# A change to a kernel

A Trainium2 kernel in Tile for eight cores. Each change is traced through the code before it is run; then its result is given, and at the end why.

## The reference

~~~python
import jax, jax.numpy as jnp
from jax import lax
import numpy as np
D_MODEL = 1024
BATCH = 1
SEQ = 1024
DEPTH = 1
GRID_W = 64
CTX_LEN = 256
N_Q_HEADS = 8
N_KV_HEADS = 2
HEAD_DIM = 64
GROUP = N_Q_HEADS // N_KV_HEADS
ATTN_DIM = N_Q_HEADS * HEAD_DIM
KV_DIM = N_KV_HEADS * HEAD_DIM
CONV_DIM = D_MODEL - ATTN_DIM
MIX_DIM = ATTN_DIM + CONV_DIM
CONV_K = 3
OFF_K = ATTN_DIM
OFF_V = OFF_K + KV_DIM
OFF_B = OFF_V + KV_DIM
OFF_C = OFF_B + CONV_DIM
OFF_U = OFF_C + CONV_DIM
MIX_IN_DIM = OFF_U + CONV_DIM
D_FF = 2816
N_MOD = 9
ROPE_THETA = 10000.0
Q_BLOCK = 128
ATTN_SCALE = HEAD_DIM ** -0.5
EPS = 1e-6
kernel_name = "hybrid_dit_attn_shortconv_macaron"
def rmsnorm(x, g):
    x32 = x.astype(jnp.float32)
    y = x32 * lax.rsqrt(jnp.mean(x32 * x32, axis=-1, keepdims=True) + EPS)
    return (y * g.astype(jnp.float32)).astype(x.dtype)
def modulate(h, shift, scale):
    return h * (1 + scale) + shift
def swiglu(h, w_in, w_out):
    gate, up = jnp.split(h @ w_in, 2, axis=-1)
    return (jax.nn.silu(gate) * up) @ w_out
def axial_rope_tables(n_tokens):
    rows = n_tokens // GRID_W
    row = jnp.repeat(jnp.arange(rows, dtype=jnp.float32), GRID_W)
    col = jnp.tile(jnp.arange(GRID_W, dtype=jnp.float32), rows)
    n_freq = HEAD_DIM // 4
    inv = ROPE_THETA ** (-jnp.arange(n_freq, dtype=jnp.float32) / n_freq)
    ang = jnp.concatenate([row[:, None] * inv, col[:, None] * inv], axis=-1)
    return jnp.cos(ang)[:, None, :], jnp.sin(ang)[:, None, :]
def apply_rope(x, cos, sin):
    xr = x.astype(jnp.float32).reshape(x.shape[:-1] + (HEAD_DIM // 2, 2))
    x0, x1 = xr[..., 0], xr[..., 1]
    out = jnp.stack([x0 * cos - x1 * sin, x0 * sin + x1 * cos], axis=-1)
    return out.reshape(x.shape).astype(x.dtype)
def gqa_softmax(q, k, v):
    s = jnp.einsum('bqkgd,bskd->bkgqs', q, k, preferred_element_type=jnp.float32) * ATTN_SCALE
    p = jax.nn.softmax(s, axis=-1).astype(v.dtype)
    return jnp.einsum('bkgqs,bskd->bqkgd', p, v)
def latent_attention(q, k, v, kc, vc):
    b, s = q.shape[:2]
    nb = s // Q_BLOCK
    k_all = jnp.concatenate([kc, k], axis=1)
    v_all = jnp.concatenate([vc, v], axis=1)
    qb = q.reshape(b, nb, Q_BLOCK, N_KV_HEADS, GROUP, HEAD_DIM).transpose(1, 0, 2, 3, 4, 5)
    o = lax.map(lambda qi: gqa_softmax(qi, k_all, v_all), qb)
    return o.transpose(1, 0, 2, 3, 4, 5).reshape(b, s, ATTN_DIM)
def context_attention(q, kc, vc):
    b, l = q.shape[:2]
    o = gqa_softmax(q.reshape(b, l, N_KV_HEADS, GROUP, HEAD_DIM), kc, vc)
    return o.reshape(b, l, ATTN_DIM)
def short_conv3(u, w):
    up = jnp.pad(u, ((0, 0), (1, 1), (0, 0)))
    return up[:, :-2] * w[0] + up[:, 1:-1] * w[1] + up[:, 2:] * w[2]
def split_heads(p, q_norm, k_norm):
    b, l = p.shape[:2]
    q = rmsnorm(p[..., :OFF_K].reshape(b, l, N_Q_HEADS, HEAD_DIM), q_norm)
    k = rmsnorm(p[..., OFF_K:OFF_V].reshape(b, l, N_KV_HEADS, HEAD_DIM), k_norm)
    v = p[..., OFF_V:OFF_B].reshape(b, l, N_KV_HEADS, HEAD_DIM)
    gb, gc, u = p[..., OFF_B:OFF_C], p[..., OFF_C:OFF_U], p[..., OFF_U:]
    return q, k, v, gb, gc, u
def setup_float32(seed: int = 0) -> dict:
    key = jax.random.key(0)
    ks = jax.random.split(key, 24)
    f32 = jnp.float32
    nrm = lambda k, shape, s: jax.random.normal(k, shape, f32) * s
    gain = lambda k, shape: 1.0 + 0.05 * jax.random.normal(k, shape, f32)
    return {
        "x": nrm(ks[0], (BATCH, SEQ, D_MODEL), 1.0),
        "c": nrm(ks[1], (BATCH, D_MODEL), 1.0),
        "ctx": nrm(ks[2], (BATCH, CTX_LEN, D_MODEL), 1.0),
        "c_ctx": nrm(ks[3], (D_MODEL,), 1.0),
        "w_ada": nrm(ks[4], (DEPTH, D_MODEL, N_MOD * D_MODEL), 0.5 * D_MODEL ** -0.5),
        "b_ada": nrm(ks[5], (DEPTH, N_MOD * D_MODEL), 0.02),
        "norm_ffn1": gain(ks[6], (DEPTH, D_MODEL)),
        "w_ffn1_in": nrm(ks[7], (DEPTH, D_MODEL, 2 * D_FF), D_MODEL ** -0.5),
        "w_ffn1_out": nrm(ks[8], (DEPTH, D_FF, D_MODEL), D_FF ** -0.5),
        "norm_mix": gain(ks[9], (DEPTH, D_MODEL)),
        "w_mix_in": nrm(ks[10], (DEPTH, D_MODEL, MIX_IN_DIM), D_MODEL ** -0.5),
        "q_norm": gain(ks[11], (DEPTH, HEAD_DIM)),
        "k_norm": gain(ks[12], (DEPTH, HEAD_DIM)),
        "conv_w": nrm(ks[13], (DEPTH, CONV_K, CONV_DIM), CONV_K ** -0.5),
        "attn_out_norm": gain(ks[14], (DEPTH, ATTN_DIM)),
        "conv_out_norm": gain(ks[15], (DEPTH, CONV_DIM)),
        "w_mix_out": nrm(ks[16], (DEPTH, MIX_DIM, D_MODEL), MIX_DIM ** -0.5),
        "norm_ffn2": gain(ks[17], (DEPTH, D_MODEL)),
        "w_ffn2_in": nrm(ks[18], (DEPTH, D_MODEL, 2 * D_FF), D_MODEL ** -0.5),
        "w_ffn2_out": nrm(ks[19], (DEPTH, D_FF, D_MODEL), D_FF ** -0.5),
        "final_norm": gain(ks[20], (D_MODEL,)),
    }
def reference_float32(x, c, ctx, c_ctx, w_ada, b_ada, norm_ffn1, w_ffn1_in, w_ffn1_out,
              norm_mix, w_mix_in, q_norm, k_norm, conv_w, attn_out_norm, conv_out_norm,
              w_mix_out, norm_ffn2, w_ffn2_in, w_ffn2_out, final_norm):
    b, s, d = x.shape
    cos, sin = axial_rope_tables(s)
    for l in range(DEPTH):
        update_ctx = l < DEPTH - 1
        m = (jax.nn.silu(c) @ w_ada[l] + b_ada[l]).reshape(b, 1, N_MOD, d)
        mc = (jax.nn.silu(c_ctx) @ w_ada[l] + b_ada[l]).reshape(1, 1, N_MOD, d)
        x = x + 0.5 * m[:, :, 2] * swiglu(modulate(rmsnorm(x, norm_ffn1[l]), m[:, :, 0], m[:, :, 1]),
                                          w_ffn1_in[l], w_ffn1_out[l])
        ctx = ctx + 0.5 * mc[:, :, 2] * swiglu(modulate(rmsnorm(ctx, norm_ffn1[l]), mc[:, :, 0], mc[:, :, 1]),
                                               w_ffn1_in[l], w_ffn1_out[l])
        px = modulate(rmsnorm(x, norm_mix[l]), m[:, :, 3], m[:, :, 4]) @ w_mix_in[l]
        pc = modulate(rmsnorm(ctx, norm_mix[l]), mc[:, :, 3], mc[:, :, 4]) @ w_mix_in[l]
        q, k, v, gb, gc, u = split_heads(px, q_norm[l], k_norm[l])
        qc, kc, vc, gbc, gcc, uc = split_heads(pc, q_norm[l], k_norm[l])
        a = latent_attention(apply_rope(q, cos, sin), apply_rope(k, cos, sin), v, kc, vc)
        sc = gb * short_conv3(gc * u, conv_w[l])
        mix = jnp.concatenate([rmsnorm(a, attn_out_norm[l]), rmsnorm(sc, conv_out_norm[l])], axis=-1)
        x = x + m[:, :, 5] * (mix @ w_mix_out[l])
        if update_ctx:
            ac = context_attention(qc, kc, vc)
            scc = gbc * short_conv3(gcc * uc, conv_w[l])
            mixc = jnp.concatenate([rmsnorm(ac, attn_out_norm[l]), rmsnorm(scc, conv_out_norm[l])], axis=-1)
            ctx = ctx + mc[:, :, 5] * (mixc @ w_mix_out[l])
            ctx = ctx + 0.5 * mc[:, :, 8] * swiglu(modulate(rmsnorm(ctx, norm_ffn2[l]), mc[:, :, 6], mc[:, :, 7]),
                                                   w_ffn2_in[l], w_ffn2_out[l])
        x = x + 0.5 * m[:, :, 8] * swiglu(modulate(rmsnorm(x, norm_ffn2[l]), m[:, :, 6], m[:, :, 7]),
                                          w_ffn2_in[l], w_ffn2_out[l])
    return rmsnorm(x, final_norm)
_drawn_inputs = setup_float32
def setup_float32(seed=0):
    import zlib
    import numpy as np
    out = dict(_drawn_inputs(seed))
    spreads = {}
    factors = {'ctx': 3.343,
     'norm_ffn1': 7.09,
     'norm_mix': 3.115,
     'q_norm': 8.0,
     'k_norm': 8.0,
     'attn_out_norm': 26.546,
     'conv_out_norm': 24.854,
     'norm_ffn2': 7.902}
    for name, (base, spread) in spreads.items():
        noise = np.random.default_rng([zlib.crc32(name.encode()), seed]).standard_normal(out[name].shape)
        drawn = base * np.exp(spread * noise) if base else spread * noise
        out[name] = __import__('jax').numpy.asarray(drawn.astype(out[name].dtype))
    for name, factor in factors.items():
        out[name] = (out[name] * factor).astype(out[name].dtype)
    return out
def setup_inputs():
    return {k: jnp.asarray(v).astype(jnp.bfloat16) for k, v in setup_float32(0).items()}
def reference(**inputs):
    out = reference_float32(**{k: v.astype(jnp.float32) for k, v in inputs.items()})
    return jax.tree.map(lambda v: v.astype(jnp.bfloat16), out)
~~~

## The kernel

This version passes the check below. Parts that the changes do not touch are left out, as marked.

~~~python
import numpy as np
import ml_dtypes
from concourse import mybir, bass
from concourse.libnrt import (
    PhysicalAddress,
    get_dma_mask_from_physical,
    logical_to_physical_core_id,
)
BF = mybir.dt.bfloat16
F16 = mybir.dt.float16
F32 = mybir.dt.float32
AF = mybir.ActivationFunctionType
ALU = mybir.AluOpType
AX = mybir.AxisListType.X
POOL = mybir.EngineType.Pool
EPS = 1e-6
IB = [(0, 2), (2, 5), (5, 8), (8, 11)]
SEND_AFTER = {3: (0, 4), 7: (4, 8), 9: (8, 10), 10: (10, 11)}
def input_shard_spec():
    return {"x": (None, ("core_a", "core_b"), None), "ctx": (None, ("core_a", "core_b"), None)}
def _tables():
    eye = np.eye(128, dtype=np.float32)
# ... lines 23 to 41 left out
def kernel(tc, ins, outs):
    nc = tc.nc
    V, S, P, T = nc.vector, nc.scalar, nc.gpsimd, nc.tensor
    G = [list(range(8))]
# ... lines 46 to 55 left out
    ORDERED = {mybir.EngineType.PE, mybir.EngineType.Activation, mybir.EngineType.DVE}
    def arms(n, peer):
        for arm in tc.SwitchCoreId([POOL], n=n):
            lg = arm.logical
            rank = lg % 8
            dst = peer(rank)
            if n == 128:
                pd = arm.pa.phys ^ 1
            else:
                pd = logical_to_physical_core_id(
                    (lg % 128) - rank + dst, arm.node_id_4, trn_type="TRN2"
                )
            pa = PhysicalAddress.from_phys(pd)
            mask = get_dma_mask_from_physical(arm.pa.phys % 128, pd)
            yield rank, arm.pa.rid, pa.pnc, mask
# ... lines 71 to 74 left out
    ):
        def ps(dt=F32, tag="ps"):
            return pp.tile([128, 512 if dt == F32 else 1024], dt, name=tag, tag=tag, bufs=6 if tag == "ps" else 2)
        bulks = []
        def load(out, in_, depth=3):
            d = nc.sync.dma_start(out=out, in_=in_)
            if len(bulks) >= depth:
                tc.add_manual_dep(
                    d.ins, bulks[-depth].ins.name,
                    mybir.DependencyInfo(mybir.DependencyClass.Sync, mybir.DependencyReason.DATA),
                    reason="pace",
                )
            bulks.append(d)
            return d
        adaA = cp.tile([128, 8, 4], F32, name="adaA")
        adaB = cp.tile([128, 8, 14], F32, name="adaB")
        recv1 = cp.tile([128, 11, 160], F16, name="recv1")
        KAB = cp.tile([128, 2, 8, 160], F16, name="KAB")
        KA, KB = KAB[:, 0], KAB[:, 1]
        vall = cp.tile([128, 8, 160], F16, name="vall")
        edges = cp.tile([128, 10, 8], F16, name="edges")
        h2r = recv1[:].rearrange("p a c -> p (a c)")[:, 0:1024].rearrange("p (t c) -> p t c", t=8)
        recv2 = KAB[:].rearrange("p a r c -> p (a r c)")[:, 0:1408].rearrange("p (t c) -> p t c", t=11)
        warm = cp.tile([128, 512], F16, name="warm", tag="gu")
# ... lines 99 to 104 left out
        ct = cp.tile([16, 128], BF, name="ct")
        nc.sync.dma_start(out=ct[0:8], in_=ins["c"].rearrange("o (t p) -> (o t) p", p=128))
        nc.sync.dma_start(out=ct[8:16], in_=ins["c_ctx"].rearrange("(t p) -> t p", p=128))
        cbf = cp.tile([128, 480], BF, name="cbf")
        S.dma_start(out=cbf[:], in_=dbf[:, :])
        idb, blk = cbf[:, 0:128], cbf[:, 256:384]
        xeo = cp.tile([128, 2, 1024], BF, name="xeo", tag="wgc")
        xce = cp.tile([64, 1024], BF, name="xce", tag="xc")
        xd, cd = ins["x"][0], ins["ctx"][0]
        S.dma_start(out=xeo[:, 0], in_=xd[0:128, :])
        S.dma_start(out=xeo[:, 1], in_=xd[128:256, :])
        S.dma_start(out=xce[:], in_=cd[:, :])
        prm0 = cp.tile([24, 128], BF, name="prm0")
        S.dma_start(out=prm0[0:16], in_=ins["b_ada"][:, 0:2048].rearrange("o (t p) -> (o t) p", p=128))
        S.dma_start(out=prm0[16:24], in_=ins["norm_ffn1"].rearrange("o (t p) -> (o t) p", p=128))
        c16 = cp.tile([128, 256], F16, name="c16")
        V.tensor_copy(c16[:], cbf[:, 0:256])
        idf, perm = c16[:, 0:128], c16[:, 128:256]
        sel16 = cp.tile([64, 64], F16, name="sel16")
        V.tensor_copy(sel16[:], cbf[0:64, bass.ds(jv * 32 + 384, 64)])
        selb = cp.tile([64, 32], BF, name="selb")
        V.tensor_copy(selb[:], cbf[0:64, bass.ds(jv * 32 + 384, 32)])
        prm = cp.tile([94, 128], BF, name="prm")
        def pin(inst, other, sync):
            tc.add_manual_dep(
                inst.ins, other.ins.name,
                mybir.DependencyInfo(
                    mybir.DependencyClass.Sync if sync else mybir.DependencyClass.NoSync, mybir.DependencyReason.DATA
                ),
                reason="order",
            )
            return inst
        def load_prm(behind):
            def ld(**kw):
                pin(P.dma_start(**kw), behind, True)
# ... lines 140 to 143 left out
            ld(
                out=prm[72:76].rearrange("t (h d) -> t h d", h=2),
                in_=ins["attn_out_norm"].rearrange("o (h t d) -> (o t) h d", h=2, d=64),
            )
            ld(out=prm[80:92], in_=ins["conv_w"][0].rearrange("w (t p) -> (w t) p", p=128))
            for r0, nm in ((92, "q_norm"), (93, "k_norm")):
                for hh in range(2):
                    ld(out=prm[r0:r0 + 1, hh * 64:hh * 64 + 64], in_=ins[nm][:, :])
        wada = ins["w_ada"][0].rearrange("(k p) f -> p k f", p=128)
        wA = cp.tile([128, 8, 256], BF, name="wA", tag="wkv")
        load(wA[:], wada[:, :, bass.ds(pid * 256, 256)])
        def load_win(w, depth):
            wv = w[0].rearrange("(k p) (h s n) -> p k h s n", p=128, h=2, s=2)
            tiles, todo = [], []
            for b, (a, e) in enumerate(IB):
                wt = cp.tile([128, 8, 2, (e - a) * 128], BF, name=f"win{b}", tag=f"win{b}")
                for kh in range(2):
                    for h in range(2):
                        todo.append((
                            wt[:, kh * 4:kh * 4 + 4, h, :],
                            wv[:, kh * 4:kh * 4 + 4, h, bass.ds(j, 1), a * 128:e * 128],
                        ))
                tiles.append(wt)
            def go(lo, hi, behind=None):
                for o, i in todo[lo:hi]:
                    d = load(o, i, depth)
                    if behind is not None:
                        pin(d, behind, True)
                        behind = None
            return tiles, go
        def load_wout(w, depth):
            wv = w[0].rearrange("(s k p) n -> p s k n", p=128, s=2)
            tiles = {}
            for ch in range(2):
                for half in range(2):
                    wt = cp.tile([128, 11, 512], BF, name=f"wo{half}{ch}", tag=f"wo{half}{ch}")
                    for a, e in ((0, 3), (3, 6), (6, 9), (9, 11)):
                        load(
                            wt[:, a:e, :],
                            wv[:, bass.ds(j if half == 0 else jo, 1), a:e, ch * 512:ch * 512 + 512],
                            depth,
                        )
                    tiles[half, ch] = wt
            return tiles
        win1, go1 = load_win(ins["w_ffn1_in"], 3)
        go1(0, 2)
        csx = cp.tile([128, 2, 128], F32, name="csx", tag="csx")
        onesb = cp.tile([128, 128], BF, name="onesb")
        V.memset(onesb[:], 1.0)
        onesh = cp.tile([128, 128], F16, name="onesh")
        V.memset(onesh[:], 1.0)
        c1 = cp.tile([128, 1], F32, name="c1")
        V.memset(c1[:], 1.0)
        ceps = cp.tile([128, 1], F32, name="ceps")
        V.memset(ceps[:], EPS)
        def rsq(out, in_, scale):
            S.activation(out, in_, AF.Ln, bias=ceps[0:out.shape[0]], scale=scale)
            S.activation(out, out, AF.Exp, scale=-0.5)
        def warmup(n):
            pw = ps()
            for _ in range(n):
                T.matmul(pw[:], warm[:, 0:128], warm[:], start=True, stop=True)
# ... lines 206 to 209 left out
        ) as cc:
            sems = list(cc.sems)
            def bcast(dst, src, pat):
                sem = sems.pop(0)
                inc = cc.remote_dma_broadcast_einops(dst, src, remote_sem=sem, repeat=pat)
                cc.wait_inc(sem, inc, acquire=[dst])
            def pair_send(dst, src):
                sem = sems.pop(0)
                for rank, rid, pnc, mask in arms(128, lambda r: r ^ 1):
                    cc.remote_dma(dst, src, remote_sem=sem, pid=pnc, routing_id=rid, dma_engine_mask=mask)
                cc.wait_inc(sem, 16, acquire=[dst])
            m = cp.tile([128, 72, 2], F32, name="m")
            def addb(lo, hi, src, b):
                V.tensor_tensor(
                    out=m[:, lo:hi, :], in0=src, in1=b.unsqueeze(2).to_broadcast([128, hi - lo, 2]), op=ALU.add,
                )
            def gains(chunk, norm, nm):
                g = cp.tile([128, 8, 2], F32, name=nm)
                V.scalar_tensor_tensor(
                    out=g[:], in0=m[:, chunk * 8:chunk * 8 + 8, :], scalar=1.0,
                    in1=norm.unsqueeze(2).to_broadcast([128, 8, 2]), op0=ALU.add, op1=ALU.mult,
                )
                return g
            xsel = cp.tile([128, 1024], BF, name="xsel", tag="xo")
            hbuf = cp.tile([128, 2816], F16, name="h", tag="h")
            h = hbuf[:, 0:2560].rearrange("p (t a c) -> p t a c", t=8, a=2)
            with tc.manual_schedule(engines=ORDERED):
# ... lines 237 to 239 left out
                se = cp.tile([128, 16], F32, name="se")
                S.activation(se[:], pc[:, 0:16], AF.Exp, scale=-1.0)
                V.tensor_scalar(se[:], se[:], 1e30, 1e30, op0=ALU.min, op1=ALU.min)
                ss = cp.tile([128, 2], F32, name="ss")
                ssc = cp.tile([64, 1], F32, name="ssc")
                j1 = wk.tile([128, 1024], F16, name="j1", tag="junk", bufs=1)
                j2 = wk.tile([128, 1024], F16, name="j2", tag="sg")
# ... lines 247 to 250 left out
                sc = cp.tile([128, 16], F16, name="sc")
# ... lines 252 to 255 left out
                for nm, jj in (("o", jv), ("p", jvo)):
                    xh = cp.tile([128, 1024], F16, name="xn" + nm, tag="xn" + nm)
# ... lines 258 to 266 left out
                sA = cp.tile([128, 4], F32, name="sA")
                sAc = V.tensor_copy(sA[:], pa[:, 0:4])
                bcast(adaA[:], sA[:], "R p f -> S p R f")
                xh = cp.tile([64, 1024], F16, name="xnc", tag="xnc")
# ... lines 271 to 286 left out
                pr0 = cp.tile([128, 24], F32, name="pr0")
# ... lines 288 to 293 left out
                EV = "x0 c0 x1 c1 c2 c3 x4 x5", "x2 x3 c4 c5 x6 c6 x7 c7"
                for step in range(8):
                    for eng in range(2):
# ... lines 297 to 304 left out
                        if eng == 0:
                            hv = V.tensor_scalar(dst, src, gs1[:, t, v:v + 1], m[:, t, v:v + 1], op0=ALU.mult, op1=ALU.add)
                        else:
                            S.activation(dst, src, AF.Identity, bias=m[:, t, v:v + 1], scale=gs1[:, t, v:v + 1])
            pin(V.tensor_copy(xsel[:].unsqueeze(1), xeo[:, bass.ds(jv, 1)]), hv, False)
            load_prm(hv)
            wB0 = cp.tile([128, 8, 512], BF, name="wB0", tag="wgb")
            wB1 = cp.tile([128, 8, 512], BF, name="wB1", tag="wu")
            load(wB0[:], wada[:, :, bass.ds(pid * 896 + 2048, 512)])
            load(wB1[:, :, 0:384], wada[:, :, bass.ds(pid * 896 + 2560, 384)])
            wout1 = load_wout(ins["w_ffn1_out"], 3)
            wmv = ins["w_mix_in"][0].rearrange("(k p) f -> p k f", p=128)
            wmx = {}
            for nm, c0, n in (("wkv", 512, 256), ("wq", 0, 512), ("wgc", 1280, 512), ("wu", 1792, 512), ("wgb", 768, 512)):
                wt = cp.tile([128, 8, n], BF, name=nm + "t", tag=nm)
                for kh in range(n // 256):
                    kk = 8 // (n // 256)
                    load(wt[:, kh * kk:kh * kk + kk], wmv[:, kh * kk:kh * kk + kk, c0:c0 + n])
                wmx[nm] = wt
            wmo = ins["w_mix_out"][0]
            wmot = cp.tile([128, 8, 1024], BF, name="wmot", tag="wmo")
# ... lines 326 to 331 left out
            def gated(g, u, n, hid_out):
                e = wk.tile([128, 320], F32, name="sg", tag="sg")
                S.activation(e[:, 0:n], g[:, 0:n], AF.Exp, scale=-1.0)
                V.tensor_scalar(e[:, 0:n], e[:, 0:n], 1e30, 1e30, op0=ALU.min, op1=ALU.min)
                S.activation(e[:, 0:n], e[:, 0:n], AF.Ln, bias=c1[:])
                S.activation(e[:, 0:n], e[:, 0:n], AF.Exp, scale=-1.0)
                V.tensor_tensor(out=e[:, 0:n], in0=e[:, 0:n], in1=g[:, 0:n], op=ALU.mult)
                return V.tensor_tensor(
                    out=hid_out, in0=e[:, 0:n].rearrange("p (a c) -> p a c", a=2),
                    in1=u[:, 0:n].rearrange("p (a c) -> p a c", a=2), op=ALU.mult,
                )
            sB = cp.tile([128, 14], F32, name="sB")
            xT = cp.tile([128, 8, 160], BF, name="xT", tag="xT")
            def ada_rest():
                pb_ = ps(tag="acc")
                for i in range(7):
                    w_, c0 = (wB0, i * 128) if i < 4 else (wB1, (i - 4) * 128)
                    for k in range(8):
                        T.matmul(pb_[:, 2 * i:2 * i + 2], w_[:, k, c0:c0 + 128], scv[:, k, :], start=(k == 0), stop=(k == 7))
                V.tensor_copy(sB[:], pb_[:, 0:14])
                bcast(adaB[:], sB[:], "R p f -> S p R f")
            def x_transposed():
                pb, pbc = ps(BF, "acc"), ps(tag="acc")
                for t in range(8):
                    T.transpose(pb[:, t * 128:t * 128 + 128], xsel[:, t * 128:t * 128 + 128], idb)
                    T.matmul(pbc[:, t * 32:t * 32 + 32], xce[:, t * 128:t * 128 + 128], selb[:], start=True, stop=True)
                V.tensor_copy(xT[:, :, 0:128], pb[:].rearrange("p (t c) -> p t c", t=8))
                V.tensor_copy(xT[:, :, 128:160], pbc[:, 0:256].rearrange("p (t c) -> p t c", t=8))
            hid = cp.tile([128, 2, 11, 160], F16, name="hid", tag="hid")
# ... lines 361 to 378 left out
            pr = cp.tile([128, 94], F32, name="pr")
# ... lines 380 to 383 left out
            gate1 = cp.tile([128, 8, 2], F32, name="gate1")
            V.tensor_scalar(gate1[:], m[:, 16:24, :], 0.5, None, op0=ALU.mult)
            gq, gk = pr[:, 92:93], pr[:, 93:94]
            cosq = cp.tile([128, 128], F16, name="cosq")
            sinq = cp.tile([128, 128], F16, name="sinq")
            gq8 = cp.tile([128, 1], F32, name="gq8")
# ... lines 390 to 392 left out
            cosk = cp.tile([128, 160], F16, name="cosk")
            sink = cp.tile([128, 160], F16, name="sink")
# ... lines 395 to 399 left out
            permq = cp.tile([128, 128], F16, name="permq")
            permk = cp.tile([128, 128], F16, name="permk")
            V.tensor_scalar(permq[:], perm, gq8[:], None, op0=ALU.mult)
            V.tensor_scalar(permk[:], perm, gk, None, op0=ALU.mult)
            qAB = cp.tile([128, 2, 512], F16, name="qAB", tag="xp")
# ... lines 405 to 407 left out
            nbx = cp.tile([128, 4, 65], BF, name="nbx")
            P.memset(nbx[:], 0.0)
            x1 = cp.tile([128, 8, 160], F32, name="x1", tag="x1")
            mid = cp.tile([128, 2816], F16, name="mid", tag="h")
# ... lines 412 to 416 left out
            for ch in range(2):
# ... lines 418 to 426 left out
                for q in range(4):
# ... lines 428 to 433 left out
                    sq = wk.tile([128, 160], BF, name="sq1", tag="sq1")
                    S.activation(sq[:], x1[:, t, :], AF.Square)
                    T.matmul(ss1[:, 0:160], onesb[:], sq[:], start=(t == 0), stop=(t == 7))
                    E = V if t == 7 else P
# ... lines 438 to 440 left out
            with tc.manual_schedule(engines=ORDERED | {POOL}):
                vaug = cp.tile([128, 10, 2, 128], F16, name="vaug", tag="hid")
                P.memset(vaug[:], 1.0)
                r1h = cp.tile([128, 160], F16, name="r1h")
                r1f = wk.tile([128, 160], F32, name="r1f", tag="tm")
                S.activation(r1f[:], ss1[:, 0:160], AF.Ln, bias=ceps[:], scale=1.0 / 1024)
                S.activation(r1h[:], r1f[:], AF.Exp, scale=-0.5)
                hm = cp.tile([128, 8, 160], F16, name="hm", tag="xT")
# ... lines 449 to 459 left out
                def zero(bank):
                    T.matmul(bank[:], zl, zb[32:64], start=True, stop=False, skip_group_check=True)
                def busy(n):
                    pw = ps()
                    for _ in range(n):
                        T.matmul(pw[:], idf, zb, start=True, stop=True)
# ... lines 466 to 475 left out
                def proj(w, p_, t0, t1):
                    for t in range(t0, t1):
                        for k in range(8):
                            T.matmul(p_[:, t * 128:t * 128 + 128], w[:, k, t * 128:t * 128 + 128], hm[:, k, 0:128], start=(k == 0), stop=(k == 7))
                ks = cp.tile([128, 160], F16, name="ks")
                vs = cp.tile([128, 160], F16, name="vs")
                kxb = wk.tile([128, 160], F16, name="kxb", bufs=1)
                ksq = wk.tile([128, 160], BF, name="ksq", tag="sq1")
                krr = wk.tile([128, 160], F32, name="krr", tag="tm")
                kt1 = wk.tile([128, 160], F32, name="kt1", tag="sg")
                kt2 = wk.tile([128, 160], F32, name="kt2", tag="sg")
# ... lines 487 to 499 left out
                qxb = wk.tile([128, 512], F16, name="qxb", tag="pT", bufs=3)
                qsq = wk.tile([128, 512], BF, name="qsq", tag="pT", bufs=3)
                win2, go2 = load_win(ins["w_ffn2_in"], 3)
                qrf = wk.tile([128, 512], F32, name="qrf", tag="sg")
                qrr = wk.tile([128, 512], F16, name="qrr", tag="pT", bufs=3)
                qt1 = wk.tile([128, 512], F16, name="qt1", tag="junk", bufs=1)
                qt2 = wk.tile([128, 512], F16, name="qt2", tag="sg")
# ... lines 507 to 510 left out
                wout2 = load_wout(ins["w_ffn2_out"], 3)
                P.tensor_tensor(out=f4(qt1[:]), in0=f4(qxb[:]), in1=bc4(cosq), op=ALU.mult)
                bcast(vall[:], vs[:], "R p f -> S p R f")
                gcp = ps()
                proj(wgc, gcp, 0, 2)
                qss, qpm = ps(), ps()
                T.matmul(qpm[:], permq[:], qxb[:], start=True, stop=True)
                T.matmul(qss[:], blk, qsq[:], start=True, stop=True)
                S.activation(qrf[:], qss[:], AF.Ln, bias=ceps[:], scale=1.0)
                S.activation(qrr[:], qrf[:], AF.Exp, scale=-0.5)
                V.tensor_tensor(out=f4(qt2[:]), in0=f4(qpm[:]), in1=bc4(sinq), op=ALU.mult)
                proj(wgc, gcp, 2, 4)
                gcs = wk.tile([128, 512], F16, name="gcs", tag="pT", bufs=3)
# ... lines 524 to 536 left out
                us = wk.tile([128, 512], F16, name="us", tag="pT", bufs=3)
                S.copy(us[:], up[:])
                gu = cp.tile([128, 4, 130], F16, name="gu", tag="gu")
# ... lines 540 to 543 left out
                es = cp.tile([128, 4, 2], F16, name="es")
                P.tensor_copy(es[:], gu[:, :, 1:129:127])
                bcast(edges[:, 1:9, :], es[:].rearrange("p t c -> p (t c)"), "R p f -> S p R f")
                gbs = cp.tile([128, 512], F16, name="gbs", tag="csx")
# ... lines 548 to 552 left out
                mx = cp.tile([128, 4, 2, 3], F32, name="mx")
                aT = cp.tile([128, 4, 128], F32, name="aT", tag="xnc")
                ag = cp.tile([128, 4, 128], F16, name="ag", tag="xc")
                asq = cp.tile([128, 4, 128], BF, name="asq", tag="xo")
                CH = ((0, 512), (512, 1024), (1024, 1280))
                P1 = [(kv, c) for c in range(3) for kv in range(2)]
                def score(n):
                    t, i = divmod(n, 6)
                    kv, c = P1[i]
                    a, e = CH[c]
                    sp = ps()
                    T.matmul(sp[:, 0:e - a], qf[kv][:, t * 128:t * 128 + 128], Kf[kv][:, a:e], start=True, stop=True)
                    V.reduce_max(mx[:, t, kv, c:c + 1], sp[:, 0:e - a], axis=AX)
                    if i == 5:
                        maxrow(t)
                def maxrow(t):
                    V.tensor_reduce(nbx[:, t, 0:1], mx[:, t, 1, :], axis=AX, op=ALU.max, negate=True)
                    V.tensor_reduce(nbx[:, t, 64:65], mx[:, t, 0, :], axis=AX, op=ALU.max, negate=True)
                def rows(t):
                    rp = ps()
                    T.matmul(rp[0:65, 0:128], nbx[:, t, :], idb, start=True, stop=True)
                    cq = slice(t * 128, t * 128 + 128)
                    S.copy(qA[64:65, cq], rp[64:65, 0:128])
                    S.copy(qB[0:1, cq], rp[0:1, 0:128])
                def vtrans(b):
                    pv = ps(F16)
                    for i in range(5):
                        kt = b * 5 + i
                        T.transpose(pv[:, i * 128:i * 128 + 128], vflat[:, kt * 128:kt * 128 + 128], idf)
                    S.copy(vaug[:, b * 5:b * 5 + 5, :, 0:64], pv[:, 0:640].rearrange("p (i g c) -> p i g c", i=5, g=2))
# ... lines 583 to 597 left out
                def conv_edges():
                    V.tensor_copy(gu[:, :, 0:1], ev[:, bass.ds(pidv, 1), :, 1:2].rearrange("p r t c -> p (r t) c"))
                    V.tensor_copy(gu[:, :, 129:130], ev[:, bass.ds(pidv + 2, 1), :, 0:1].rearrange("p r t c -> p (r t) c"))
                scx = cp.tile([128, 4, 128], F32, name="scx", tag="xnp")
                scn = cp.tile([128, 4, 128], F16, name="scn")
                def conv():
                    cv = ps()
                    for t in range(4):
                        for w in range(3):
                            T.matmul(cv[:, t * 128:t * 128 + 128], dcv[:, 4 * w + t], gu[:, t, w:w + 128], start=(w == 0), stop=(w == 2))
                    V.tensor_tensor(out=scx[:].rearrange("p t c -> p (t c)"), in0=cv[:], in1=gbs[:], op=ALU.mult)
                def conv_square():
                    sq = wk.tile([128, 512], BF, name="csq", tag="sg")
                    S.activation(sq[:], scx[:].rearrange("p t c -> p (t c)"), AF.Square)
                    return sq
                def conv_norm(sq):
                    sp = ps()
                    for t in range(4):
                        T.matmul(sp[:, 0:128], onesb[:], sq[:, t * 128:t * 128 + 128], start=(t == 0), stop=(t == 3))
                    rr = wk.tile([128, 128], F32, name="crr", tag="tm")
                    rsq(rr[:], sp[:, 0:128], 1.0 / 512)
                    for t in range(4):
                        P.tensor_scalar(scx[:, t], scx[:, t], pr[:, 76 + t:77 + t], None, op0=ALU.mult)
                    P.tensor_tensor(out=scn[:], in0=scx[:], in1=rr[:].unsqueeze(1).to_broadcast([128, 4, 128]), op=ALU.mult)
                accs = {}
                lis = {}
                def finish_l(t):
                    acc = accs[t]
                    li = wk.tile([64, 256], F32, name="li", tag="li", bufs=1)
                    if t == 3:
                        V.reciprocal(li[:], acc[64:128, 0:256])
                    else:
                        S.activation(li[:], acc[64:128, 0:256], AF.Ln)
                        S.activation(li[:], li[:], AF.Exp, scale=-1.0)
                    lis[t] = li
# ... lines 633 to 645 left out
                ptx = wk.tile([128, 2, 512], F16, name="ptx", tag="junk", bufs=1)
                pts = {}
                def st_(n):
                    t, g = divmod(n, 5)
                    st = ps()
                    for b in range(4):
                        kv, kt = divmod(g * 4 + b, 10)
                        T.matmul(
                            st[:, b * 128:b * 128 + 128], Kf[kv][:, kt * 128:kt * 128 + 128],
                            qf[kv][:, t * 128:t * 128 + 128], start=True, stop=True,
                        )
                    pt_ = ptx[:, n % 2] if n % 4 > 1 else wk.tile([128, 512], F16, name="pT", tag="pT", bufs=3)[:]
                    S.activation(pt_, st[:], AF.Exp)
                    pts[n] = pt_
                def pv_(n):
                    t, g = divmod(n, 5)
                    if g == 0:
                        accs[t] = ps(tag="acc")
                    for b in range(4):
                        kv, kt = divmod(g * 4 + b, 10)
                        T.matmul(
                            accs[t][:, kv * 128:kv * 128 + 128], vaug[:, kt, kv, :], pts[n][:, b * 128:b * 128 + 128],
                            start=(kt == 0), stop=(kt == 9),
                        )
                    if g == 4:
                        finish_l(t)
# ... lines 672 to 698 left out
                def mixout(src, w, last):
                    for t in range(8):
                        for k in range(4):
                            T.matmul(
                                yb[t // 4][:, (t % 4) * 128:(t % 4) * 128 + 128], w[:, k, t * 128:t * 128 + 128], src[:, k],
                                start=False, stop=(last and k == 3), skip_group_check=True,
                            )
# ... lines 706 to 709 left out
                raf = wk.tile([128, 128], F32, name="raf", tag="tm")
                ra = wk.tile([128, 128], F16, name="ra")
                S.activation(raf[:], ssa[:, 0:128], AF.Ln, bias=ceps[:], scale=1.0 / 512)
                S.activation(ra[:], raf[:], AF.Exp, scale=-0.5)
                an = cp.tile([128, 4, 128], F16, name="an", tag="gu")
# ... lines 715 to 719 left out
                x2 = cp.tile([128, 8, 128], F32, name="x2", tag="wkv")
                x2g = cp.tile([128, 8, 128], F16, name="x2g", tag="xp")
                ss2 = ps(tag="acc")
                for t in range(8):
# ... lines 724 to 727 left out
                    sq = wk.tile([128, 160], BF, name="sq1", tag="sq1")
# ... lines 729 to 735 left out
                r2f = wk.tile([128, 128], F32, name="r2f", tag="tm")
                r2h = wk.tile([128, 128], F16, name="r2h", tag="ra")
                S.activation(r2f[:], ss2[:, 0:128], AF.Ln, bias=ceps[:], scale=1.0 / 1024)
                S.activation(r2h[:], r2f[:], AF.Exp, scale=-0.5)
                h2 = cp.tile([128, 8, 128], F16, name="h2", tag="xno")
                for t in range(0, 8, 4):
                    for q in range(t, t + 4, 2):
                        V.tensor_tensor(
                            out=h2[:, q:q + 2], in0=x2g[:, q:q + 2], in1=r2h[:].unsqueeze(1).to_broadcast([128, 2, 128]), op=ALU.mult
                        )
                        V.tensor_scalar(h2[:, q], h2[:, q], m[:, 48 + q, 0:1], None, op0=ALU.add)
                        S.activation(h2[:, q + 1], h2[:, q + 1], AF.Identity, bias=m[:, 49 + q, 0:1])
                    pair_send(h2r[:, t:t + 4, :], h2[:, t:t + 4, :])
            hid2 = cp.tile([128, 2, 11, 128], F16, name="hid2", tag="wu")
            gus = {}
            finA = cp.tile([128, 8, 512], F16, name="finA", tag="wgb")
            finB = cp.tile([128, 8, 512], F16, name="finB", tag="wgc")
            def f2in(b, i, half):
                if half == 0:
                    gus[i] = ps(), ps()
                cols = slice((i - IB[b][0]) * 128, (i - IB[b][0]) * 128 + 128)
                src = (h2, h2r)[half]
                for h_ in range(2):
                    for k in range(8):
                        T.matmul(
                            gus[i][h_][:, half * 128:half * 128 + 128], win2[b][:, k, h_, cols], src[:, k],
                            start=(k == 0), stop=(k == 7),
                        )
            def token_major():
                x2h = cp.tile([128, 8, 128], F16, name="x2h", tag="xc")
                P.tensor_copy(x2h[:], x2[:])
                xt2 = cp.tile([128, 1024], F16, name="xt2", tag="xnp")
                pb = ps(F16, "acc")
                for t in range(8):
                    T.transpose(pb[:, t * 128:t * 128 + 128], x2h[:, t], idf)
                S.copy(xt2[:], pb[:])
                m8 = cp.tile([128, 1024], F32, name="m8", tag="wq")
                for b in range(2):
                    pm = ps(tag="acc")
                    for t in range(4):
                        dg = wk.tile([128, 128], F16, name="dg")
                        V.tensor_scalar(dg[:], idf, m[:, 64 + b * 4 + t, 0:1], 0.5, op0=ALU.mult, op1=ALU.mult)
                        T.matmul(pm[:, t * 128:t * 128 + 128], onesh[:], dg[:], start=True, stop=True)
                    S.copy(m8[:, b * 512:b * 512 + 512], pm[:])
                return xt2, m8
            for b, (a, e) in enumerate(IB):
                for i in range(a, e):
                    if i == 0:
                        f2in(0, 0, 0)
                        f2in(0, 1, 0)
                    if i > 1:
                        f2in(b, i, 0)
                    f2in(b, i, 1)
                    done = gated(*gus[i], 256, hid2[:, :, i, :])
                    if i in SEND_AFTER:
                        s, t = SEND_AFTER[i]
# ... lines 792 to 794 left out
                    if i in (3, 7):
                        pin(P.memset((finA if i == 3 else finB)[:], 0.0), done, True)
        r3s = cp.tile([128, 8, 2], F32, name="r3s")
        P.memset(r3s[:], 0.0)
        fnB = cp.tile([128, 1024], BF, name="fnB", tag="xo")
        nc.sync.dma_start(out=fnB[:], in_=ins["final_norm"][:].partition_broadcast(128))
        x3 = cp.tile([128, 1024], F32, name="x3", tag="wkv")
        xf = cp.tile([128, 1024], F16, name="xf", tag="xno")
        s3 = cp.tile([128, 3], F32, name="s3")
        r3 = cp.tile([128, 2], F32, name="r3")
        V.memset(r3[:], 1.0)
        part = cp.tile([128, 1], F32, name="part")
        with tc.collective(replica_groups=G, shared_outs=[finA[:], finB[:], r3s[:]], sems=4) as cc:
            sems = list(cc.sems)
            def gather(dst, src):
                sem = sems.pop(0)
                for rank, rid, pnc, mask in arms(512, lambda r: 0):
                    if rank == 0:
                        cc.wait_entry_barrier(synchronizes=[finA[:], finB[:], r3s[:]])
                        cc.wait_inc(sem, RECV0, acquire=[dst])
                    else:
                        cc.remote_dma(dst[:, rank], src, remote_sem=sem, pid=pnc, routing_id=rid, dma_engine_mask=mask)
            for pi, (c0, c1_) in enumerate(((0, 512), (512, 896), (896, 1024))):
                o = ps()
                ch, a = c0 // 512, c0 % 512
                n = c1_ - c0
                for half in range(2):
                    for k in range(11):
                        lhs = hid2[:, 0, k, :] if half == 0 else recv2[:, k, :]
                        T.matmul(o[:, 0:n], lhs, wout2[half, ch][:, k, a:a + n], start=(half == 0 and k == 0), stop=(half == 1 and k == 10))
                cs_ = slice(c0, c1_)
                V.tensor_tensor(out=x3[:, cs_], in0=o[:, 0:n], in1=m8[:, cs_], op=ALU.mult)
                V.tensor_tensor(out=x3[:, cs_], in0=x3[:, cs_], in1=xt2[:, cs_], op=ALU.add)
                junk = wk.tile([128, 1024], F16, name="junk", tag="junk", bufs=1)
                S.activation(junk[:, 0:n], x3[:, cs_], AF.Square, accum_out=s3[:, pi:pi + 1])
                V.tensor_tensor(out=xf[:, cs_], in0=x3[:, cs_], in1=fnB[:, cs_], op=ALU.mult)
                gather((finA, finB)[ch][:, :, a:a + n], xf[:, cs_])
                if pi == 1:
                    V.tensor_tensor(out=part[:], in0=s3[:, 0:1], in1=s3[:, 1:2], op=ALU.add)
                    V.tensor_scalar(part[:], part[:], 1.0 / 1024, EPS, op0=ALU.mult, op1=ALU.add)
            S.activation(r3[:, 0:1], s3[:, 2:3], AF.Ln, bias=part[:], scale=1.0 / 1024)
            S.activation(r3[:, 0:1], r3[:, 0:1], AF.Exp, scale=-0.5)
            gather(r3s[:], r3[:])
            od = outs[0][0]
            obA = cp.tile([128, 4, 1024], BF, name="obA", tag="win0")
            obB = cp.tile([128, 4, 1024], BF, name="obB", tag="win1")
            for r in range(8):
                ob = (obA, obB)[r // 4][:, r % 4]
                if r == 0:
                    V.tensor_scalar(ob, xf[:], r3[:, 0:1], None, op0=ALU.mult)
                elif r % 3 == 2:
                    S.mul(ob[:, 0:512], finA[:, r], r3s[:, r, 0:1])
                    S.mul(ob[:, 512:1024], finB[:, r], r3s[:, r, 0:1])
                else:
                    V.tensor_scalar(ob[:, 0:512], finA[:, r], r3s[:, r, 0:1], None, op0=ALU.mult)
                    V.tensor_scalar(ob[:, 512:1024], finB[:, r], r3s[:, r, 0:1], None, op0=ALU.mult)
                nc.sync.dma_start(out=od[r * 128:r * 128 + 128, :], in_=ob)
RECV0 = 3 * 16 + 4 * 8
~~~

## The check

Each version is built for the chip and then run in the instruction-level simulator with its race detector on. The run must end, and the outputs must be finite and agree with the reference within bounds. A version can fail by a data race, a semaphore race, a deadlock, NaN or inf, wrong values, a read of memory that it has not written, or a refusal by the build. The simulator fills memory that was never written with NaN and refuses most reads of bytes that still belong to an earlier tile. Tile gives a tile its slot at its first write; tiles of one tag take their slots in the order in which the code first writes them, while other ready work may be reordered; a deadlock over slots is found when the kernel is built.

## Change 1, to the kernel above

~~~diff
--- before.py
+++ after.py
@@ -152,6 +152,14 @@
         wada = ins["w_ada"][0].rearrange("(k p) f -> p k f", p=128)
         wA = cp.tile([128, 8, 256], BF, name="wA", tag="wkv")
         load(wA[:], wada[:, :, bass.ds(pid * 256, 256)])
+        def batch(todo, depth):
+            def go(lo, hi, behind=None):
+                for o, i in todo[lo:hi]:
+                    d = load(o, i, depth)
+                    if behind is not None:
+                        pin(d, behind, True)
+                        behind = None
+            return go
         def load_win(w, depth):
             wv = w[0].rearrange("(k p) (h s n) -> p k h s n", p=128, h=2, s=2)
             tiles, todo = [], []
@@ -164,27 +172,20 @@
                             wv[:, kh * 4:kh * 4 + 4, h, bass.ds(j, 1), a * 128:e * 128],
                         ))
                 tiles.append(wt)
-            def go(lo, hi, behind=None):
-                for o, i in todo[lo:hi]:
-                    d = load(o, i, depth)
-                    if behind is not None:
-                        pin(d, behind, True)
-                        behind = None
-            return tiles, go
+            return tiles, batch(todo, depth)
         def load_wout(w, depth):
             wv = w[0].rearrange("(s k p) n -> p s k n", p=128, s=2)
-            tiles = {}
+            tiles, todo = {}, []
             for ch in range(2):
                 for half in range(2):
                     wt = cp.tile([128, 11, 512], BF, name=f"wo{half}{ch}", tag=f"wo{half}{ch}")
                     for a, e in ((0, 3), (3, 6), (6, 9), (9, 11)):
-                        load(
+                        todo.append((
                             wt[:, a:e, :],
                             wv[:, bass.ds(j if half == 0 else jo, 1), a:e, ch * 512:ch * 512 + 512],
-                            depth,
-                        )
+                        ))
                     tiles[half, ch] = wt
-            return tiles
+            return tiles, batch(todo, depth)
         win1, go1 = load_win(ins["w_ffn1_in"], 3)
         go1(0, 2)
         csx = cp.tile([128, 2, 128], F32, name="csx", tag="csx")
@@ -312,7 +313,8 @@
             wB1 = cp.tile([128, 8, 512], BF, name="wB1", tag="wu")
             load(wB0[:], wada[:, :, bass.ds(pid * 896 + 2048, 512)])
             load(wB1[:, :, 0:384], wada[:, :, bass.ds(pid * 896 + 2560, 384)])
-            wout1 = load_wout(ins["w_ffn1_out"], 3)
+            wout1, gow1 = load_wout(ins["w_ffn1_out"], 3)
+            gow1(0, 16)
             wmv = ins["w_mix_in"][0].rearrange("(k p) f -> p k f", p=128)
             wmx = {}
             for nm, c0, n in (("wkv", 512, 256), ("wq", 0, 512), ("wgc", 1280, 512), ("wu", 1792, 512), ("wgb", 768, 512)):
@@ -508,7 +510,8 @@
                 bc4 = lambda a: a[:].unsqueeze(1).to_broadcast([128, 4, 128])
                 S.copy(qxb[:], qps[:])
                 go2(0, 16, S.activation(qsq[:], qps[:], AF.Square))
-                wout2 = load_wout(ins["w_ffn2_out"], 3)
+                wout2, gow2 = load_wout(ins["w_ffn2_out"], 3)
+                gow2(0, 9)
                 P.tensor_tensor(out=f4(qt1[:]), in0=f4(qxb[:]), in1=bc4(cosq), op=ALU.mult)
                 bcast(vall[:], vs[:], "R p f -> S p R f")
                 gcp = ps()
@@ -744,12 +747,13 @@
                             out=h2[:, q:q + 2], in0=x2g[:, q:q + 2], in1=r2h[:].unsqueeze(1).to_broadcast([128, 2, 128]), op=ALU.mult
                         )
                         V.tensor_scalar(h2[:, q], h2[:, q], m[:, 48 + q, 0:1], None, op0=ALU.add)
-                        S.activation(h2[:, q + 1], h2[:, q + 1], AF.Identity, bias=m[:, 49 + q, 0:1])
+                        hl = S.activation(h2[:, q + 1], h2[:, q + 1], AF.Identity, bias=m[:, 49 + q, 0:1])
                     pair_send(h2r[:, t:t + 4, :], h2[:, t:t + 4, :])
+            gow2(9, 16, hl)
             hid2 = cp.tile([128, 2, 11, 128], F16, name="hid2", tag="wu")
             gus = {}
             finA = cp.tile([128, 8, 512], F16, name="finA", tag="wgb")
-            finB = cp.tile([128, 8, 512], F16, name="finB", tag="wgc")
+            finB = cp.tile([128, 8, 514], F16, name="finB", tag="wgc")
             def f2in(b, i, half):
                 if half == 0:
                     gus[i] = ps(), ps()
@@ -783,7 +787,8 @@
                     if i == 0:
                         f2in(0, 0, 0)
                         f2in(0, 1, 0)
-                    if i > 1:
+                        f2in(1, 2, 0)
+                    if i > 2:
                         f2in(b, i, 0)
                     f2in(b, i, 1)
                     done = gated(*gus[i], 256, hid2[:, :, i, :])
@@ -794,27 +799,26 @@
                         xt2, m8 = token_major()
                     if i in (3, 7):
                         pin(P.memset((finA if i == 3 else finB)[:], 0.0), done, True)
-        r3s = cp.tile([128, 8, 2], F32, name="r3s")
-        P.memset(r3s[:], 0.0)
+        r3s = finB[:, :, 512:514].bitcast(F32)
         fnB = cp.tile([128, 1024], BF, name="fnB", tag="xo")
         nc.sync.dma_start(out=fnB[:], in_=ins["final_norm"][:].partition_broadcast(128))
         x3 = cp.tile([128, 1024], F32, name="x3", tag="wkv")
-        xf = cp.tile([128, 1024], F16, name="xf", tag="xno")
+        xf = cp.tile([128, 1026], F16, name="xf", tag="xno")
         s3 = cp.tile([128, 3], F32, name="s3")
-        r3 = cp.tile([128, 2], F32, name="r3")
-        V.memset(r3[:], 1.0)
+        r3 = xf[:, 1024:1026].bitcast(F32)
+        r3l = cp.tile([128, 1], F32, name="r3l")
         part = cp.tile([128, 1], F32, name="part")
-        with tc.collective(replica_groups=G, shared_outs=[finA[:], finB[:], r3s[:]], sems=4) as cc:
+        with tc.collective(replica_groups=G, shared_outs=[finA[:], finB[:]], sems=3) as cc:
             sems = list(cc.sems)
             def gather(dst, src):
                 sem = sems.pop(0)
                 for rank, rid, pnc, mask in arms(512, lambda r: 0):
                     if rank == 0:
-                        cc.wait_entry_barrier(synchronizes=[finA[:], finB[:], r3s[:]])
+                        cc.wait_entry_barrier(synchronizes=[finA[:], finB[:]])
                         cc.wait_inc(sem, RECV0, acquire=[dst])
                     else:
                         cc.remote_dma(dst[:, rank], src, remote_sem=sem, pid=pnc, routing_id=rid, dma_engine_mask=mask)
-            for pi, (c0, c1_) in enumerate(((0, 512), (512, 896), (896, 1024))):
+            for pi, (c0, c1_) in enumerate(((0, 512), (512, 832), (832, 1024))):
                 o = ps()
                 ch, a = c0 // 512, c0 % 512
                 n = c1_ - c0
@@ -828,25 +832,26 @@
                 junk = wk.tile([128, 1024], F16, name="junk", tag="junk", bufs=1)
                 S.activation(junk[:, 0:n], x3[:, cs_], AF.Square, accum_out=s3[:, pi:pi + 1])
                 V.tensor_tensor(out=xf[:, cs_], in0=x3[:, cs_], in1=fnB[:, cs_], op=ALU.mult)
-                gather((finA, finB)[ch][:, :, a:a + n], xf[:, cs_])
+                if pi < 2:
+                    gather((finA, finB)[ch][:, :, a:a + n], xf[:, cs_])
                 if pi == 1:
                     V.tensor_tensor(out=part[:], in0=s3[:, 0:1], in1=s3[:, 1:2], op=ALU.add)
                     V.tensor_scalar(part[:], part[:], 1.0 / 1024, EPS, op0=ALU.mult, op1=ALU.add)
-            S.activation(r3[:, 0:1], s3[:, 2:3], AF.Ln, bias=part[:], scale=1.0 / 1024)
-            S.activation(r3[:, 0:1], r3[:, 0:1], AF.Exp, scale=-0.5)
-            gather(r3s[:], r3[:])
+            S.activation(r3l[:], s3[:, 2:3], AF.Ln, bias=part[:], scale=1.0 / 1024)
+            S.activation(r3, r3l[:], AF.Exp, scale=-0.5)
+            gather(finB[:, :, 320:514], xf[:, 832:1026])
             od = outs[0][0]
             obA = cp.tile([128, 4, 1024], BF, name="obA", tag="win0")
             obB = cp.tile([128, 4, 1024], BF, name="obB", tag="win1")
             for r in range(8):
                 ob = (obA, obB)[r // 4][:, r % 4]
                 if r == 0:
-                    V.tensor_scalar(ob, xf[:], r3[:, 0:1], None, op0=ALU.mult)
+                    V.tensor_scalar(ob, xf[:, 0:1024], r3, None, op0=ALU.mult)
                 elif r % 3 == 2:
                     S.mul(ob[:, 0:512], finA[:, r], r3s[:, r, 0:1])
-                    S.mul(ob[:, 512:1024], finB[:, r], r3s[:, r, 0:1])
+                    S.mul(ob[:, 512:1024], finB[:, r, 0:512], r3s[:, r, 0:1])
                 else:
                     V.tensor_scalar(ob[:, 0:512], finA[:, r], r3s[:, r, 0:1], None, op0=ALU.mult)
-                    V.tensor_scalar(ob[:, 512:1024], finB[:, r], r3s[:, r, 0:1], None, op0=ALU.mult)
+                    V.tensor_scalar(ob[:, 512:1024], finB[:, r, 0:512], r3s[:, r, 0:1], None, op0=ALU.mult)
                 nc.sync.dma_start(out=od[r * 128:r * 128 + 128, :], in_=ob)
 RECV0 = 3 * 16 + 4 * 8
~~~

### Trace

1. The diff, in order.
 - A `batch` helper is added, and `load_win` returns `batch(todo, depth)`: same sync-queue loads.
 - `load_wout` collects 16 slices into `todo` and returns a go function (tags wo00, wo10, wo01, wo11).
 - `gow1(0, 16)`; `gow2(0, 9)`, then `gow2(9, 16, hl)` after the h2 loop.
 - `hl` names the last ACT write of h2.
 - `finB` becomes [128, 8, 514] F16 (tag wgc).
 - `f2in(1, 2, 0)` moves to i == 0, and the guard becomes `i > 2` (PSUM tag "ps").
 - `r3s` and `r3` become F32 bitcasts inside finB and xf; xf is 1026 wide (tag xno); r3l is new; two memsets go.
 - The collective has 3 semaphores and shares finA and finB.
 - The output split becomes 512 / 320 / 192, and the last gather carries r3 with the third piece.
 - The final reads of xf and finB are sliced.

2. `batch` uses `load` and `pin`. Both are defined before `wada`, so the closures resolve. For `load_win`, 4 blocks x 2 kh x 2 h give 16 entries, and the body of `go` is the removed one. This part is a rename.

3. `load_wout` order: ch0 half0 is entries 0-3, ch0 half1 is 4-7, ch1 half0 is 8-11, ch1 half1 is 12-15. `gow1(0, 16)` issues all of them in the old order. Four tiles are now named before any load, but a slot is taken at the first write and each tile has its own tag, so naming order does not matter. `gow2(0, 9)` covers 0..8 and `gow2(9, 16, hl)` covers 9..15: 16 loads, none twice and none missing. Tile wo01 receives slice 0:3 early and 3:11 late; wo11 is written wholly late. Both are read only by the output matmuls `wout2[half, ch]`, traced after the loads.

4. Can the wait on `hl` close a cycle? `hl` is the ACT write of `h2[:, 7]` (t = 4, q = 6). It needs x2g, r2h and m. Printed sync-queue work traced after load 9 is loads 10 to 15, `fnB` and the output stores, none of which feeds h2. Load 9 also paces on `bulks[-3]`, which is load 6; load 10 paces on load 7. Those are earlier. The edge runs backward only, and `go2(0, 16, S.activation(...))` already pins a load to an ACT instruction. If load 10 were scheduled before load 9, it would still write its own slice only. No cycle appears.

5. PSUM: "ps" has 6 buffers and "acc" has 2, which is all 8 banks. At i = 0, gus[0], gus[1] and gus[2] take 2 each, so 6 of 6. Does something then need a seventh before one is freed? Next is `f2in(0, 0, 1)`, which writes gus[0], already held, and `gated(*gus[0])` reads it and frees 2. i = 1 allocates nothing. At i = 2, b = 1, the guard is false, and `f2in(1, 2, 1)` finds gus[2] filled from `win2[1]` with cols (2-2)*128 = 0..128, the same block as the early call. At i = 3, `f2in(1, 3, 0)` takes the banks of gus[0], whose release needs only earlier work. i = 10 is alike. `token_major` uses "acc". Earlier "ps" users end in work traced before h2. Six banks suffice.

6. Two groups share each gus bank: half 0 in columns 0:128, half 1 in 128:256. Half 0 of gus[2] stops before half 1 starts. The Trainium skill's PSUM page says a `first_mm` clears written-bits over the bank and leaves data, so a finished half 0 is kept. Holding it longer changes nothing.

7. Bytes: finB is 8 x 514 x 2 = 8224 per partition against the tag's 8192, +32. xf is 2052 against 2048, padded +32. r3s (64) and r3 (8, padded to 32) go, and r3l (4, padded to 32) arrives. Net: 32 + 32 - 64 - 32 + 32 = 0. The total is not at risk.

8. Bitcast alignment: r3s for row r starts at 1028r + 1024 bytes, and 1028 = 4 x 257, so every row is 4-byte aligned. Shape is [128, 8, 1], so `r3s[:, r, 0:1]` is valid. r3 starts at byte 2048 of xf, shape [128, 1]. The SBUF page's element-size rule is met. Both serve as [P, 1] F32 scalars, r3 on VectorE and r3s on VectorE and ScalarE, starting at partition 0.

9. Who writes r3s before its read? On every core `P.memset(finB[:], 0.0)` at i = 7 covers 512:514, replacing the removed memset. On rank 0, the third gather writes finB columns 320:514 and `acquire=[dst]` names those columns. Elsewhere the zeros remain and products are finite. `shared_outs` and `wait_entry_barrier` name all of finB, which includes those columns, so dropping r3s from the lists loses no bytes.

10. Column split: pi = 0 gives ch 0, a 0, n 512; pi = 1 gives ch 1, a 0, n 320; pi = 2 gives ch 1, a 320, n 192, so weights 320:512. Gathers go to finA 0:512, finB 0:320 and finB 320:514 from xf 832:1026. Both sides of the last are 194 wide: 192 values plus two halves of r3. Destinations are disjoint. Statistics: part sums s3 columns 0 and 1, divides and adds EPS; the Ln adds column 2. All 1024 columns are counted once.

11. Semaphores: gather is called for pi 0, pi 1 and once at the end: 3 pops of 3. Each receives seven sends; `RECV0` = 80 is unchanged, and masks depend on core pairs, not width. Each gather has its own semaphore.

12. Is xf 832:1026 complete when sent? V writes 832:1024 at pi = 2 and `S.activation(r3, r3l[:], ...)` writes 1024:1026; both are traced before the gather, in the tile it reads. Old `r3[:, 1:2]` needed the memset; it no longer exists. r3l is written by the Ln before the Exp reads it.

13. Raw bits: the low half of an F32 r3, seen as F16, has an all-ones exponent about once in 32 values. Is this an arithmetic NaN? Both DMA sides are F16, so no cast occurs and bytes move intact; all arithmetic reads go through the F32 view. `memset` writes zero bits. Only a finiteness test on a DMA's F16 view would object, and no printed line shows one.

14. Weighing: no fault was followed to a failure. The riskiest access is r3 carried as two F16 columns, closed by the equal-dtype copy and by `acquire=[dst]` over 320:514. Next is the full PSUM tag at i = 0, closed by `gated(*gus[0])` freeing two banks before gus[3]. The forecast is a pass, with the raw-bit columns the remaining doubt.

Verdict before the run: it passes the check (chance of passing: 77 in 100).

### Result

The version produced NaN or inf.

~~~text
concourse.bass_interp.WorkerFailure: Worker process crashed during simulation: 2 (exit code 1), 3 (exit code 1), 4 (exit code 1), 5 (exit code 1), 6 (exit code 1), 8 (exit code 1)
Worker 2 raised bass_rust.NonfiniteError: xf_3627 has 3 nan elements, 0.01208118556701031%
(The other workers' errors are in this exception's `raised`, and on stderr.)
~~~

## Trying a fix

Step 13 names the mechanism but dismisses it. 3 of 128 x 194 = 24832 elements is 0.01208 %: the last gather's `xf[:, 832:1026]`, where raw F32 halves of `r3` can read as F16 NaN. The repair must send the statistic as two finite F16 values and sum them.

~~~diff
--- before.py
+++ after.py
@@ -800,5 +800,5 @@
                     if i in (3, 7):
                         pin(P.memset((finA if i == 3 else finB)[:], 0.0), done, True)
-        r3s = finB[:, :, 512:514].bitcast(F32)
+        r3s = cp.tile([128, 8, 1], F32, name="r3s", tag="csx")
         fnB = cp.tile([128, 1024], BF, name="fnB", tag="xo")
         nc.sync.dma_start(out=fnB[:], in_=ins["final_norm"][:].partition_broadcast(128))
@@ -806,5 +806,4 @@
         xf = cp.tile([128, 1026], F16, name="xf", tag="xno")
         s3 = cp.tile([128, 3], F32, name="s3")
-        r3 = xf[:, 1024:1026].bitcast(F32)
         r3l = cp.tile([128, 1], F32, name="r3l")
         part = cp.tile([128, 1], F32, name="part")
@@ -839,6 +838,11 @@
                     V.tensor_scalar(part[:], part[:], 1.0 / 1024, EPS, op0=ALU.mult, op1=ALU.add)
             S.activation(r3l[:], s3[:, 2:3], AF.Ln, bias=part[:], scale=1.0 / 1024)
-            S.activation(r3, r3l[:], AF.Exp, scale=-0.5)
+            S.activation(r3l[:], r3l[:], AF.Exp, scale=-0.5)
+            V.tensor_copy(xf[:, 1024:1025], r3l[:])
+            V.scalar_tensor_tensor(
+                out=xf[:, 1025:1026], in0=xf[:, 1024:1025], scalar=-1.0, in1=r3l[:], op0=ALU.mult, op1=ALU.add,
+            )
             gather(finB[:, :, 320:514], xf[:, 832:1026])
+            V.tensor_tensor(out=r3s[:], in0=finB[:, :, 512:513], in1=finB[:, :, 513:514], op=ALU.add)
             od = outs[0][0]
             obA = cp.tile([128, 4, 1024], BF, name="obA", tag="win0")
@@ -847,5 +851,5 @@
                 ob = (obA, obB)[r // 4][:, r % 4]
                 if r == 0:
-                    V.tensor_scalar(ob, xf[:, 0:1024], r3, None, op0=ALU.mult)
+                    V.tensor_scalar(ob, xf[:, 0:1024], r3l[:], None, op0=ALU.mult)
                 elif r % 3 == 2:
                     S.mul(ob[:, 0:512], finA[:, r], r3s[:, r, 0:1])
~~~

Both sent columns are now arithmetic F16 values: the rounded statistic, at most 1000 because of EPS, and its small remainder. Their sum restores it closely, and on other ranks the memset gives zero. `r3s` needs 32 bytes in the `csx` slot, whose printed users end with `conv`, so no space is added. The three semaphores and `RECV0` stay. The remaining risk is a second fault in code after the send, which the failing cores had not reached. Chance of passing: 88 in 100.

The patched version passed the check.

The pass confirms that the last send now has finite operands and that the results stay within bounds; the patched version was not run on a chip. The patch only quiets the check, since a chip would have moved the raw bits unchanged. It keeps the merged gather, but gives up the exact F32 `r3` at the receiver and adds three VectorE instructions. "The repair must send the statistic as two finite F16 values" is too strong: `gather(r3s[:], r3[:])` in the first kernel sent it as F32.

## Why change 1 failed

The deciding rule comes from the message: the simulator tests a transfer's source for finiteness in the dtype of the view through which it is read, so bits that are a sound F32 value can fail as F16. Before the change, `gather(r3s[:], r3[:])` sent the statistic as F32, and the F16 gathers carried only computed F16 values.

On a chip an equal-dtype copy moves the bits unchanged, so only the checker objects.

The trace in hindsight. Step 13 reached the place and then let it go: "Only a finiteness test on a DMA's F16 view would object, and no printed line shows one." It assumed that the test covers only arithmetic results. The printed check lists "NaN or inf" among the failures beside the demand on the outputs, so the operand of a remote send was not excluded.

The step also stopped its own arithmetic short. One value in 32, over 128 partitions and seven sending cores, is 896 values and about 28 hits, which is close to certain rather than a remaining doubt. Step 14 then ranked it as a doubt under a pass.

Step 8 closed the bitcast on alignment and on its F32 readers; it did not ask which dtype the send reads, the point left to step 13. The recounts in steps 7, 10 and 11 (net 0 bytes, 192 + 2 = 194 columns, 3 semaphores with 80 each) hold.

To carry over. When a change packs F32 values into a 16-bit tile and sends them under the 16-bit dtype, count how many of the 16-bit halves read as NaN or inf in that dtype, since this simulator tests the send's source in the dtype of the view that the send reads; a value split into two finite 16-bit parts, which the receiver adds, stays finite.
